# A change to a kernel

A Trainium2 kernel in raw Bass. Each change is traced through the code before it is run; then its result is given, and at the end why.

## The inputs

From the reference program:

~~~python
D_MODEL = 1024
BATCH = 1
SEQ = 512
DEPTH = 1
GRID_W = 64
CTX_LEN = 256
GLA_HEADS = 4
GLA_DK = 64
GLA_DV = 128
GLA_KEY = GLA_HEADS * GLA_DK
GLA_VAL = GLA_HEADS * GLA_DV
GLA_RANK = 16
GLA_CHUNK = 64
GATE_NORMALIZER = 16.0
POOL_WINDOWS = (2, 4, 8, 16)
POOL_GROUPS = 4
POOL_CH = 128
POOL_WIDTH = POOL_GROUPS * POOL_CH
N_BRANCHES = 2
N_EXPERTS = 16
D_EXPERT = 1024
EC_CAPACITY = 2
EPS = 1e-6
CTX_COLS = (GLA_KEY, GLA_VAL, GLA_RANK, GLA_RANK)
N_CTX_COLS = GLA_KEY + GLA_VAL + 2 * GLA_RANK
ALL_COLS = (N_CTX_COLS, GLA_KEY, GLA_VAL, POOL_WIDTH, N_BRANCHES * D_MODEL)
D_IN = N_CTX_COLS + GLA_KEY + GLA_VAL + POOL_WIDTH + N_BRANCHES * D_MODEL
DEPTH_2 = 2
HEAD_DIM = 64
ROPE_THETA = 10000.0
NORM_EPS = 1e-6
QUERY_BLOCK = 128
N_MEM = 256
SWA_HEADS = 8
SWA_KV_HEADS = 2
SWA_WINDOW = 128
NSA_HEADS = 8
NSA_KV_GROUPS = 2
NSA_CMP_BLOCK = 32
NSA_CMP_STRIDE = 16
NSA_SEL_BLOCK = 64
NSA_N_SEL = 16
NSA_WINDOW = 512
NSA_FORCE_BONUS = 1e4
MLA_HEADS = 8
N_BRANCH = 3
def setup_inputs(seed=0):
    out = dict(first_inputs(seed))
    for name, value in second_inputs(seed + 1).items():
        if name != "x":
            out[name + "_2"] = value
    return out
def setup_inputs(seed=0):
    import zlib
    import numpy as np
    out = dict(_drawn_inputs(seed))
    spreads = {}
    factors = {'ctx': 2.72,
     'c_ctx': 3.761,
     'norm1_g': 6.382,
     'norm2_g': 7.023,
     'b_decay': 6.935,
     'gla_norm_g': 8.0,
     'swa_sinks_2': 5.187,
     'nsa_pe_k_2': 8.0,
     'nsa_pe_v_2': 2.712,
     'mla_q_norm_2': 4.65,
     'mla_kv_norm_2': 2.802,
     'norm_xattn_2': 3.425}
    for name, (base, spread) in spreads.items():
        noise = np.random.default_rng([zlib.crc32(name.encode()), seed]).standard_normal(out[name].shape)
        drawn = base * np.exp(spread * noise) if base else spread * noise
        out[name] = jnp.asarray(drawn.astype(out[name].dtype))
    for name, factor in factors.items():
        out[name] = (out[name] * factor).astype(out[name].dtype)
    return out
~~~

## The kernel

This version passes the check below. Parts that the changes do not touch are left out, as marked.

~~~python
from collections import namedtuple
from contextlib import ExitStack
import concourse.bass as bass
from concourse import mybir
import numpy as np
F32 = mybir.dt.float32
I32 = mybir.dt.int32
U32 = mybir.dt.uint32
ALU = mybir.AluOpType
ACT = mybir.ActivationFunctionType
AX = mybir.AxisListType
P = 128
T, D, CTX, MEM = 512, 1024, 256, 256
KD, TT = D // P, T // P
# ... lines 15 to 18 left out
LAYERS = 2
# ... lines 20 to 23 left out
NFF = FF // P
MLA_D, MLA_R, MLA_C = 96, 384, 256
EPS = 1e-6
MASKED = -1e30
SLOT = 8
RING = 8
# ... lines 30 to 39 left out
SLOTS_ONE, SLOTS_EXPERT, SLOTS_LAYER = slots_of(TILES_ONE), TILES_EXPERT // SLOT, slots_of(TILES_LAYER)
SLOTS_MEM = TILES_MEM // SLOT
MEM_PAIRS = (1, 2, 3, 4)
EXPERT = [entry for pair in range(E // 2) for step in range(6)
# ... lines 44 to 46 left out
LAYER_AT = [SLOTS_ONE + len(EXPERT), SLOTS_ONE + len(EXPERT) + SLOTS_LAYER]
# ... lines 48 to 52 left out
    first = [(SLOTS_ONE + i) % RING for i in range(RING)]
# ... lines 54 to 57 left out
    last, before, count, used = {}, [], [], {}
    for s, p in enumerate(place):
        before.append(last.get(p))
        last[p] = s
# ... lines 62 to 64 left out
PLACE, BEFORE, LANDINGS = ring_places()
def numbered(stages):
    first, n = {}, 0
    for name, count in stages:
        first[name] = n
# ... lines 70 to 85 left out
LATE_AFTER = ([f"pool{g}" for g in range(4)] + ["k0", "k2", "r", "q0", "q1"]
              + [f"pm{t}_{i}" for t in range(3) for i in range(2)] + ["pm3_0"])
LATE_AT = dict(zip(LATE_AFTER, LATE))
# ... lines 89 to 109 stand in the diff
    for key, nk in ([(("m", 0), KD), ("rms_2", KD), ("rms_f1", KD)]
                    + [((name, l), nk) for l in range(LAYERS)
# ... lines 112 to 119 left out
    at, n = {}, 0
    for name, width in parts:
        at[name] = (n, width)
# ... lines 123 to 151 left out
    add = np.full((TT, P, CB), MASKED / 10, np.float32)
# ... lines 153 to 180 left out
def two_blocks(nc, stream, xT_d, ctxT_d, memT_d, pos_d, cst_d, cs1_d, cse_d, inv_d, pr1_d, pr2_d, out_d):
    ctx = ExitStack()
    with ctx:
        def sb(name, shape, dt=F32):
            return ctx.enter_context(nc.sbuf_tensor(name, shape, dt))
        def sem(name):
            return ctx.enter_context(nc.semaphore(name))
# ... lines 188 to 198 left out
        bank = ctx.enter_context(nc.psum_tensor("bank", [P, 8, 512], F32))
        ARENA = 28112
        arena = sb("arena", [P, ARENA])
# ... lines 202 to 211 left out
        cs1 = carve(N_CS1)
        c2 = carve(KD * 32, "p (k c) -> p k c", k=KD)
        hc = carve(2048, "p (k t) -> p k t", k=KD)
# ... lines 215 to 238 left out
        posi = y[:, 7, :].bitcast(I32)
        yflat = y[:, :, :].rearrange("p k t -> p (k t)")
        inv = yflat[:, 0:2048].rearrange("p (g t) -> p g t", g=4)
        pT = yflat[:, 2048:4096].rearrange("p (g t) -> p g t", g=4)
        H2 = T // 2
# ... lines 244 to 266 left out
        hmb = yflat[:, 0:2048].rearrange("p (k t) -> p k t", k=KD)
        kvb = y[:, 4:6, :]
        mem0 = yexp.rearrange("p b n -> p (b n)").rearrange("p (k t) -> p k t", k=KD)
# ... lines 270 to 283 left out
        def slot_tile(p):
            return ring[:, p, :] if p < RING else more[:, p - RING, :] if p < RING + MORE else lent[p - RING - MORE]
# ... lines 286 to 288 left out
        Q = carve(4096, "p (m t) -> p m t", m=8)
        K = carve(4096, "p (m t) -> p m t", m=8)
# ... lines 291 to 293 left out
        lat = carve(3072, "p (m t) -> p m t", m=6)
        OT = carve(2048, "p (m t) -> p m t", m=4)
        probs_from = where[0]
        probs = carve(3 * 2 * T, "p (b g n) -> p b g n", b=3, g=2)
        probsT = carve(2 * 2 * T, "p (b g n) -> p b g n", b=2, g=2)
        turn_from = where[0]
        turn1 = carve(T)
        turn2 = carve(T)
        rot = carve(2 * T, "p (b n) -> p b n", b=2)
# ... lines 303 to 307 left out
        shifted = [K[:, 2:4, :], K[:, 4:6, :]]
# ... lines 309 to 313 left out
        xfold = [lat[:, 2 * i:2 * i + 2, :].rearrange("p m t -> p (m t)") for i in range(3)] + [carve(4 * H2)]
        xfold = [a.rearrange("p (k t) -> p k t", k=4) for a in xfold]
        pflat = probs.rearrange("p b g n -> p (b g n)")
        gate_sums = [pflat[:, 512 * i:512 * i + 512] for i in range(4)]
        branch_sums = [pflat[:, 2048 + 256 * i:2048 + 256 * i + 256] for i in range(4)]
        xg = arena[:, probs_from + 1024:probs_from + 1024 + 4096].rearrange("p (k t) -> p k t", k=KD)
# ... lines 320 to 325 stand in the diff
        out_sums = [a.rearrange("p (g n) -> p g n", g=2) for a in (V[:, 0:1024], V[:, 1024:2048])]
        out_sums += [rot, pflat[:, 0:1024].rearrange("p (g n) -> p g n", g=2)]
        parts = [first_parts, Parts(xfold, gate_sums, branch_sums, branch4, ofold, oq, yfold, out_sums)]
# ... lines 329 to 342 left out
        hq = h[:, :, :].rearrange("p (u k) (v t) -> p u k v t", u=2, v=2)
        hfold = yflat.rearrange("p (i k t) -> p i k t", i=4, k=4)
        gate4 = sig[:, :, :].rearrange("p b t -> p (b t)")
        first2 = rstd[:, 0, :].rearrange("p (g t) -> p g t", g=2)
# ... lines 347 to 353 left out
        def p2(name, i=None):
            o, w = PR2[name]
            return pr2[:, o:o + w] if i is None else pr2[:, o + i:o + i + 1]
        def ce_(name):
            o, w = CSE[name]
# ... lines 359 to 372 stand in the diff
# ... lines 373 to 415 left out
        kc_copied = sem("kc_copied")
# ... lines 417 to 423 stand in the diff
# ... lines 424 to 429 left out
# ... lines 430 to 435 stand in the diff
        class Numbers:
            def __init__(self, first, made_sem, taken_sem, base, shift=0, fixed=None):
                self.first, self.made_sem, self.taken_sem = first, made_sem, taken_sem
                self.base, self.shift, self.fixed = base, shift, fixed or {}
            def no(self, name, t=0):
                return self.first[name] + t
            def bank(self, n):
                return bank[:, self.fixed.get(n, BANK0 + (self.base + n + self.shift) % BANKS), :]
            def wait_made(self, eng, n):
                eng.wait_ge(self.made_sem, self.base + n + 1)
            def wait_taken(self, eng, n):
                eng.wait_ge(self.taken_sem, self.base + n + 1)
# ... lines 448 to 549 left out
        def _(pe):
# ... lines 551 to 554 left out
                def tile(self, n=1):
                    s = self.pos // SLOT
                    assert (self.pos + n - 1) // SLOT == s
                    if s == self.seen:
                        pe.wait_ge(landed[PLACE[s]], 16 * LANDINGS[s])
                        self.seen += 1
                    a = slot_tile(PLACE[s])[:, (self.pos % SLOT) * P:(self.pos % SLOT + n) * P]
                    self.pos += n
                    return a
                def need(self, s):
                    while self.seen <= s:
                        pe.wait_ge(landed[PLACE[self.seen]], 16 * LANDINGS[self.seen])
                        self.seen += 1
                def done(self):
                    if self.held:
                        return
                    n = self.pos // SLOT - self.back
                    self.back += n
                    self.owed += n
# ... lines 574 to 579 left out
            def mm(out, lhsT, rhs, start, stop, loose=False, free=True):
                ins = pe.matmul(out, lhsT, rhs, start=start, stop=stop, skip_group_check=loose)
                if W.owed and free and not stop:
                    ins.then_inc(slot_read, W.owed)
                    W.owed = 0
                return ins
            def begin(n):
                if N[0].base + n >= BANKS:
                    N[0].wait_taken(pe, n - BANKS)
                return N[0].bank(n)
            def gemm(n, rhs, nk, width=T, m=P, normed=None):
                b = begin(n)
                for k in range(nk):
                    if normed is not None:
                        pe.wait_ge(normed[0], normed[1] + k + 1)
                    ins = mm(b[0:m, 0:width], W.tile(), rhs(k), k == 0, k == nk - 1)
                ins.then_inc(N[0].made_sem, 1)
                W.done()
            def token_part(n, quads, lhs, ks, width):
                for k in ks:
                    ins = mm(N[0].bank(n)[:, 0:width], lhs(k), quads[k][:, 0:width], k == 0, k == len(quads) - 1)
                if ks[-1] == len(quads) - 1:
                    ins.then_inc(N[0].made_sem, 1)
# ... lines 603 to 610 left out
            def ms_sum(key, width=T):
# ... lines 612 to 619 left out
                mm(bank[:, MS_BANK, 0:width], c_("ones"), sq[:, 1, 0:width], False, True).then_inc(ms_made, 1)
            def product(b, lhs, rhs, count, first, told, after=None):
                for k in range(count):
                    ins = mm(b[:, 0:H2], lhs(k), rhs(k), first and k == 0, k == count - 1, loose=True)
# ... lines 624 to 629 stand in the diff
                W.need(s0)
# ... lines 631 to 636 left out
            def merge(e):
                xfold, gate_sums, branch_sums, _, ofold, oq, _, _ = parts[min(e, 1)]
                for i in range(4):
                    s0 = MERGE_AT[e] + 3 * i
# ... lines 641 to 645 left out
                    tiles = lambda f, u: (lambda k: slot_tile(PLACE[s0 + f])[:, P * (4 * u + k):P * (4 * u + k + 1)])
                    otiles = lambda f, u: (lambda k: slot_tile(PLACE[s0 + 2])
                                           [:, P * (4 * f + 2 * u + k):P * (4 * f + 2 * u + k + 1)])
                    sums = lambda j: (lambda k: gate_sums[j][:, P * k:P * k + P])
                    osums = lambda j: (lambda k: branch_sums[j][:, P * k:P * k + P])
                    if i:
                        pe.wait_ge(mhead_made, q)
                        product(bank[:, 0, :], tiles(0, 0), lambda k: hq[:, 0, k, 0, :], 4, True, mprod_made)
                    if e == 0 and i == 0:
# ... lines 655 to 661 stand in the diff
                    product(bank[:, 1, :], sums(1), lambda k: xfold[1][:, k, :], 4, True, mprod_made)
# ... lines 663 to 1157 left out
            for l in range(LAYERS):
# ... lines 1159 to 1227 left out
                N[0].wait_taken(pe, no("a_fm", 4))
# ... lines 1229 to 1238 stand in the diff
                    w = W.tile()
                    for i, r in enumerate((slice(0, 64), slice(64, P))):
# ... lines 1241 to 1248 stand in the diff
                ins.then_inc(cmp_made, 1)
                for g in range(2):
# ... lines 1251 to 1261 stand in the diff
                        N[0].wait_taken(pe, no("b_f2", 1))
# ... lines 1263 to 1269 stand in the diff
                    if s == 2:
                        ins.then_inc(made2, 1)
                        W.done()
# ... lines 1273 to 1282 stand in the diff
                ins.then_inc(parts_made, 1)
                W.done()
                pe.wait_ge(lat_normed, 2 * l + 1)
# ... lines 1286 to 1294 stand in the diff
                pe.wait_ge(parts_copied, l + 2)
                mm(b[0:64, :], c_("turn"), turn1, True, True).then_inc(made2, 1)
# ... lines 1297 to 1300 left out
                for i in range(2):
# ... lines 1302 to 1308 stand in the diff
                def mla_ready(s):
# ... lines 1310 to 1318 left out
                        mla_tile("key", 2)
# ... lines 1320 to 1324 left out
                        mla_tile("key", 3)
# ... lines 1326 to 1354 left out
        def _(act):
# ... lines 1356 to 1358 left out
            def norm_squares(key, src, width=T, ready=None, tiles=None):
                i, sq0, add0, nk = NORMS[key]
                for k in range(nk) if tiles is None else tiles:
                    if ready is not None:
                        ready(k)
                    if k >= 2:
                        act.wait_ge(added, add0 + k - 1)
                    act.activation(sq[:, min(k, 1), 0:width], src(k), ACT.Square).then_inc(squared, 1)
# ... lines 1367 to 1379 left out
            act.drain()
# ... lines 1381 to 1383 left out
            act.wait_ge(loaded_x, 16)
# ... lines 1385 to 1404 stand in the diff
# ... lines 1405 to 1450 left out
            def merge_gates(e, between=None):
                for i in range(4):
# ... lines 1453 to 1462 left out
                    act.wait_ge(mpart_taken, 11 * q + 10)
                    act.activation(gate4[:, H2:4 * H2], gate4[:, H2:4 * H2], ACT.Sigmoid).then_inc(mtail_made, 1)
# ... lines 1465 to 1467 left out
# ... lines 1468 to 1481 stand in the diff
                act.activation(kv0[:, MEM * j:MEM * j + MEM], bank[:, j, 0:MEM], ACT.Copy).then_inc(kv_taken, 1)
# ... lines 1483 to 1546 left out
            for l in range(LAYERS):
# ... lines 1548 to 1588 left out
                if l:
                    act.wait_ge(x_made, l * KD + 1)
# ... lines 1591 to 1604 stand in the diff
                    rotated("a_fm", j, range(4))
                    if l == 0 and j:
                        norm_squares("rms_f1", lambda k: x[:, k, :], tiles=((0, 1), (2,), (3,), (4, 5, 6, 7))[j - 1])
                attend(0)
# ... lines 1609 to 1622 stand in the diff
                act.activation(cmp_hid4[64:P, :, :, 0:NCMP], bank[:, 0, :][64:P, 0:2 * NCMP]
                               .rearrange("p (g t c) -> p g t c", g=2, t=1).to_broadcast([64, 2, 4, NCMP]), ACT.Silu)
                act.drain().then_inc(cmp_silu, 1)
                for j in range(2):
                    rotated("b_f1", j, range(4))
# ... lines 1628 to 1636 stand in the diff
                N.wait_taken(act, no("b_f2", 1))
# ... lines 1638 to 1644 left out
                norm_squares(("x", l), lambda k: x[:, k, :],
                             ready=lambda k: act.wait_ge(opart_taken, 14 * (2 * l + 2 + k // 4) + 11 + k % 4))
# ... lines 1647 to 1673 left out
        def _(pool):
# ... lines 1675 to 1681 stand in the diff
                src, at, lo = u, 0, 0
                s = 1
                lo, hi = 0, 80
                while s < w:
# ... lines 1686 to 1690 left out
                    src, at, s = dst, 1 - at, 2 * s
# ... lines 1692 to 1701 left out
                src, at, s, lo, hi = base[0], 1, 1, 0, 24
                while s < w:
# ... lines 1704 to 1707 left out
                    pool.drain()
                    src, at, s = dst, 1 - at, 2 * s
                out = pT[:, g, :].rearrange("p (r c) -> p r c", r=ROWS)
# ... lines 1711 to 1716 stand in the diff
                    pool.wait_ge(squared, sq0 + k + 1)
                    if k > 1:
# ... lines 1719 to 1724 stand in the diff
            N = Numbers(ONE, made1, taken1, 0, 0, ONE_FIXED)
            n1 = N.no
            def take(N, n, out, src=None, m=P, width=512):
                N.wait_made(dve, n)
                dve.tensor_copy(out, N.bank(n)[0:m, 0:width] if src is None else src).then_inc(N.taken_sem, 1)
            def norm(src, dst, gain, slot_, nk, width=T, shift=None, inc=None):
                for k in range(nk):
                    ins = dve.scalar_tensor_tensor(out=dst(k), in0=src(k), scalar=gain(k), in1=rstd[:, slot_, 0:width],
                                                   op0=ALU.mult, op1=ALU.mult)
                    if shift is None and inc is not None:
                        ins.then_inc(inc, 1)
                if shift is not None:
                    dr()
                    for k in range(nk):
                        ins = dve.tensor_scalar(dst(k), dst(k), shift(k), None, ALU.add)
                        if inc is not None:
                            ins.then_inc(inc, 1)
# ... lines 1742 to 1836 left out
            def pool_merge(t, gate):
                n = n1(f"pm{t}", 1)
# ... lines 1839 to 1845 stand in the diff
# ... lines 1846 to 1908 left out
            def fold_input(step, xfold):
                (b11, b12), (b21, b22) = [[hq[:, u, :, v, :] for v in range(2)] for u in range(2)]
                if step in (2, 3):
                    dr()
                return dve.tensor_tensor(xfold[(0, 2, 1, 3)[step]], (b12, b22, b22, b21)[step],
                                         (b11, b12, xfold[0], xfold[1])[step], ALU.subtract)
# ... lines 1915 to 1977 left out
                    def onto(out, add, bank_):
                        dve.tensor_tensor(out, add, bank[:, bank_, 0:H2], ALU.add).then_inc(mpart_taken, 1)
# ... lines 1980 to 2165 left out
            dve.tensor_scalar(slot, slot, 1.0, None, ALU.subtract).then_inc(slot_made, 1)
# ... lines 2167 to 2180 stand in the diff
            MAGIC = 12582912.0
# ... lines 2182 to 2216 left out
            for pair in range(E // 2):
# ... lines 2218 to 2225 left out
                        spread(pair - 1)
# ... lines 2227 to 2233 stand in the diff
                for half in range(2):
# ... lines 2235 to 2243 left out
            for l in range(LAYERS):
                N = Numbers(LAYS[l][0], made2, taken2, LAY_BASE[l], LAY_SHIFT[l], LAY_FIXED)
                no = N.no
# ... lines 2247 to 2264 stand in the diff
                    def told(ins):
# ... lines 2266 to 2370 left out
                attend(0, lambda s: v_taken({1: 1, 5: 2, 10: 3}[s]) if s in (1, 5, 10) else None)
# ... lines 2372 to 2384 stand in the diff
                        win = bass.AP(tensor=src.tensor, offset=src.offset, ap=[list(src.ap[0]), [2, 16], [16, NCMP]])
                        ins = dve.tensor_tensor(cmpb[i][:, :, g, :], win, p2(name).rearrange("p (m o) -> p m o", o=1)
# ... lines 2387 to 2399 stand in the diff
# ... lines 2400 to 2406 left out
                def b_between(s):
                    n, i, at = no("b_f2", 1), 3, ROT["b_f2"] + 1
                    if s == 0:
                        b_tile("b_f2", 0)
# ... lines 2411 to 2415 left out
                    if s == 5:
# ... lines 2417 to 2419 left out
                        dve.tensor_tensor(Q[:, 4 + i, :], turn1, turn2, ALU.add).then_inc(taken2, 1)
# ... lines 2421 to 2432 stand in the diff
                        take(N, n, K[:, i, :])
# ... lines 2434 to 2452 left out
                dve.wait_ge(rot_made, l * N_ROT + ROT["kr"] + 1)
                dve.tensor_tensor(K[0:32, 4, :], N.bank(n)[0:32, :], cosM[0:32, :], ALU.mult)
                dve.tensor_tensor(turn2[0:32, :], rot[0:32, ROT["kr"] % 2, :], sinM[0:32, :], ALU.mult).then_inc(taken2, 1)
                dr()
# ... lines 2457 to 2463 stand in the diff
                def mla_between(s):
# ... lines 2465 to 2474 stand in the diff
                out_round(1 + l, 0)
# ... lines 2476 to 2621 left out
ROTATIONS = [("a_fm", 5), ("b_f0", 2), ("b_f1", 2), ("b_f2", 2), ("kr", 1)]
ROT, N_ROT = numbered(ROTATIONS)
ROTATED = [(name, j) for name, n in ROTATIONS for j in range(n)]
G_LAYER = 2
MERGE_SLOT, OUT_SLOT = (9, 31, 54), 66
MERGE_AT = [FIRST_MERGE] + [LAYER_AT[l] + MERGE_SLOT[b] for l in range(LAYERS) for b in range(3)]
OUT_AT = [FIRST_OUT] + [LAYER_AT[l] + OUT_SLOT for l in range(LAYERS)]
FF_AT = [LAYER_AT[0] + FF_SLOT, LAYER_AT[1] + FF_SLOT]
def weight_stream(w):
    stream = np.zeros((SLOTS, P, SLOT * P), np.float32)
    at = [0]
    def put(block, tiles=1):
# ... lines 2634 to 2645 left out
        at[0] = slots * SLOT
# ... lines 2647 to 2653 left out
        if after in LATE_AT:
# ... lines 2655 to 2807 left out
    p2 = np.zeros((LAYERS, P, N_PR2), np.float32)
# ... lines 2809 to 2824 left out
    p1, p2 = small_weights(w)
# ... lines 2826 to 2839 left out
~~~

## The check

Each version is built for the chip and then run in the instruction-level simulator with its race detector on. The run must end, and the outputs must be finite and agree with the reference within bounds. A version can fail by a data race, a semaphore race, a deadlock, NaN or inf, wrong values, a read of memory that it has not written, or a refusal by the build. The simulator fills memory that was never written with NaN and refuses most reads of bytes that still belong to an earlier tile.

## Change 1, to the kernel above

~~~diff
--- before.py
+++ after.py
@@ -89,21 +89,31 @@
 FIRST_MERGE, FIRST_OUT = SLOTS_ONE - SLOTS_MEM - 8 - 12, SLOTS_ONE - SLOTS_MEM - 8
 LAYS = [numbered([(name, n) for name, n in [
     ("a_fm", 5), ("v", 4),
-    ("kcvc", 2), ("b_f0", 2), ("b_f1", 2), ("b_f2", 2),
-    ("lat", 5), ("mla", 4), ("kr", 1), ("mla_", 12),
+    ("b_f2", 2),
+    ("lat", 1), ("mla", 4), ("kr", 1), ("mla_", 12),
     ("xq", 4), ("xo", 8),
     ("gu", 4)]]) for l in range(LAYERS)]
 LAY_BASE = [0, LAYS[0][1]]
-LAY_SHIFT = [-(LAY_BASE[l] + LAYS[l][0]["b_f2"]) % 3 for l in range(LAYERS)]
 MLA_TILES = [("rope", 0), ("swapped", 0), ("rope", 1), ("swapped", 1), ("nope", 0), ("nope", 1), ("nope", 2), ("nope", 3),
              ("key", 0), ("key", 1), ("value", 0), ("value", 1), ("key", 2), ("value", 2), ("value", 3), ("key", 3)]
 MLA = {tile: ("mla", i) if i < 4 else ("mla_", i - 4) for i, tile in enumerate(MLA_TILES)}
-LAY_FIXED = {LAYS[0][0]["v"] + 1: 6, LAYS[0][0]["v"] + 2: 7, LAYS[0][0]["v"] + 3: 6, LAYS[0][0]["b_f2"] + 1: 7}
+LAY_SHIFT = [(1 - LAY_BASE[l] - LAYS[l][0]["mla_"] - 4) % 3 for l in range(LAYERS)]
+LAY_FIXED = {LAYS[0][0]["b_f2"]: 5, LAYS[0][0]["v"] + 1: 6, LAYS[0][0]["v"] + 2: 7, LAYS[0][0]["v"] + 3: 6, LAYS[0][0]["b_f2"] + 1: 7}
 LAY_FIXED.update({LAYS[0][0][MLA[tile][0]] + MLA[tile][1]: b for tile, b in ((("value", 2), 6), (("value", 3), 7), (("key", 3), 6))})
 BANKS = 3
 BANK0 = 5
 MS_BANK = 4
 Parts = namedtuple("Parts", "xfold gate_sums branch_sums branch4 ofold oq yfold out_sums")
+SEVEN = [("kcvc", (5, 6, 7), 1), ("b_f0", (2, 3, 4), 2), ("b_f1", (5, 6, 7), 2), ("lat0", (2, 6, 7), 0), ("lat1", (1, 3, 4), 0)]
+SEVEN_SLOT = {"kcvc": 21, "b_f0": 23, "b_f1": 27, "lat0": 43, "lat1": 45}
+def seven_table():
+    at, products, takes = {}, 0, 0
+    for l in range(LAYERS):
+        for name, banks, finished in SEVEN:
+            at[name, l] = (len(at), products, takes, banks)
+            products, takes = products + 7, takes + 6 + finished
+    return at
+SEVEN_AT = seven_table()
 TWO_SUMS = ("rms_2", "final")
 def norm_table():
     out, squares, adds = {}, 0, 0
@@ -320,6 +330,15 @@
         ofold = probsT.rearrange("p b g n -> p (b g n)").rearrange("p (i k t) -> p i k t", i=4, k=2)
         oq = OT.rearrange("p (u k) (v t) -> p u k v t", u=2, v=2)
         yq = y[:, :, :].rearrange("p (u k) (v t) -> p u k v t", u=2, v=2)
+        stage = [pflat[:, 1024 * (i + 1):1024 * (i + 2)].rearrange("p (j t) -> p j t", j=2) for i in range(2)]
+        latent = [Q[:, 6, :], Q[:, 7, :], K[:, 5, :], K[:, 6, :], K[:, 7, :]]
+        tile_sums = lambda a: [a[:, 512 * i:512 * i + 512] for i in range(4)]
+        flat = lambda a: a.rearrange("p m t -> p (m t)")
+        seven_sums = {"kcvc": tile_sums(flat(Q[:, 4:8, :])), "b_f0": tile_sums(flat(OT)),
+                      "b_f1": tile_sums(probsT.rearrange("p b g n -> p (b g n)")),
+                      "lat0": tile_sums(flat(Q[:, 0:4, :])), "lat1": tile_sums(flat(K[:, 0:4, :]))}
+        seven_out = {"kcvc": [stage[0][:, j, :] for j in range(2)], "b_f0": [stage[1][:, j, :] for j in range(2)],
+                     "b_f1": [stage[0][:, j, :] for j in range(2)], "lat0": latent[0:2], "lat1": latent[2:4]}
         branch4 = arena[:, turn_from:turn_from + 2 * T]
         yfold = [a.rearrange("p m t -> p (m t)").rearrange("p (k t) -> p k t", k=4)
                  for a in (K[:, 0:2, :], K[:, 2:4, :], Q[:, 0:2, :], Q[:, 2:4, :])]
@@ -359,14 +378,11 @@
             return cse[:, o:o + w]
         landed = [sem(f"landed{i}") for i in range(WIDE)]
         slot_read = sem("slot_read")
-        loaded_x, loaded_ctx, loaded_cst, loaded_cs1 = sem("loaded_x"), sem("loaded_ctx"), sem("loaded_cst"), sem("loaded_cs1")
+        loaded_x, loaded_cst = sem("loaded_x"), sem("loaded_cst")
         loaded_pr1 = sem("loaded_pr1")
         late_made, late_copied, late_turned = sem("late_made"), sem("late_copied"), sem("late_turned")
-        loaded_inv = sem("loaded_inv")
-        loaded_moe = sem("loaded_moe")
-        loaded_pos = sem("loaded_pos")
+        loaded_scan, loaded_moe, loaded_late = sem("loaded_scan"), sem("loaded_moe"), sem("loaded_late")
         loaded_pr2 = sem("loaded_pr2")
-        loaded_mem = sem("loaded_mem")
         made1, taken1 = sem("made1"), sem("taken1")
         made2, taken2 = sem("made2"), sem("taken2")
         c2_zero, c2_ready = sem("c2_zero"), sem("c2_ready")
@@ -417,7 +433,7 @@
         h2k_made, h2k_taken = sem("h2k_made"), sem("h2k_taken")
         kr_made = sem("kr_made")
         kv_made, kv_taken, kv_stored, loaded_kv = sem("kv_made"), sem("kv_taken"), sem("kv_stored"), sem("loaded_kv")
-        loaded_hmb, hmb_made, kvb_made, kvb_taken = sem("loaded_hmb"), sem("hmb_made"), sem("kvb_made"), sem("kvb_taken")
+        hmb_made, kvb_made, kvb_taken = sem("hmb_made"), sem("kvb_made"), sem("kvb_taken")
         kvb_stored = [sem("kvb_stored0"), sem("kvb_stored1")]
         xx_made = sem("xx_made")
         hid_made, cmp_made, cmp_taken = sem("hid_made"), sem("cmp_made"), sem("cmp_taken")
@@ -430,6 +446,8 @@
         xfold_made, ofold_made, yfold_made = sem("xfold_made"), sem("ofold_made"), sem("yfold_made")
         mprod_made, mpart_taken, msnap_made = sem("mprod_made"), sem("mpart_taken"), sem("msnap_made")
         msum_made, mhead_made, mtail_made = sem("msum_made"), sem("mhead_made"), sem("mtail_made")
+        seven_made, seven_taken = sem("seven_made"), sem("seven_taken")
+        seven_snap, seven_sum = sem("seven_snap"), sem("seven_sum")
         oprod_made, opart_taken, osum_made = sem("oprod_made"), sem("opart_taken"), sem("osum_made")
         out_sem = sem("out_sem")
         out_ready = sem("out_ready")
@@ -624,6 +642,34 @@
                     if after is not None:
                         after(k)
                 ins.then_inc(told, 1)
+            def seven(name, l):
+                q, made0, taken0, (one, six, five) = SEVEN_AT[name, l]
+                s0 = LAYER_AT[l] + SEVEN_SLOT[name]
+                xf, sums_ = parts[1].xfold, seven_sums[name]
+                assert W.pos == s0 * SLOT
+                W.need(s0 + 1)
+                tiles = lambda f, u: (lambda k: slot_tile(PLACE[s0 + f])[:, P * (4 * u + k):P * (4 * u + k + 1)])
+                sums = lambda j: (lambda k: sums_[j][:, P * k:P * k + P])
+                product(bank[:, one, :], tiles(0, 0), lambda k: hq[:, 0, k, 0, :], 4, True, seven_made)
+                pe.wait_ge(seven_sum, 4 * q + 2)
+                product(bank[:, six, :], sums(1), lambda k: xf[1][:, k, :], 4, True, seven_made)
+                product(bank[:, five, :], sums(0), lambda k: xf[0][:, k, :], 4, True, seven_made)
+                pe.wait_ge(seven_snap, q + 1)
+                product(bank[:, one, :], tiles(0, 1), lambda k: hq[:, 1, k, 0, :], 4, False, seven_made)
+                pe.wait_ge(seven_sum, 4 * q + 3)
+                pe.wait_ge(seven_taken, taken0 + 1)
+                product(bank[:, six, :], sums(2), lambda k: xf[2][:, k, :], 4, False, seven_made)
+                pe.wait_ge(seven_sum, 4 * q + 4)
+                W.pos += SLOT
+                W.done()
+                pe.wait_ge(seven_taken, taken0 + 2)
+                product(bank[:, five, :], sums(3), lambda k: hq[:, 1, k, 1, :], 4, False, seven_made)
+                pe.wait_ge(seven_taken, taken0 + 4)
+                product(bank[:, six, :], tiles(1, 1), lambda k: xf[3][:, k, :], 4, False, seven_made)
+                W.pos += SLOT
+                W.done()
+            def seven_wait(name, l, n):
+                pe.wait_ge(seven_taken, SEVEN_AT[name, l][2] + n)
             def merge_head(e):
                 s0, q = MERGE_AT[e], 4 * e
                 assert W.pos == s0 * SLOT
@@ -655,7 +701,7 @@
                         pe.wait_ge(xfold_early, 1)
                         pe.wait_ge(o_made, 2)
                     elif e:
-                        pe.wait_ge(xfold_made, 1 + 2 * ((e - 1) // 3) + 1 + ((e - 1) % 3 == 2))
+                        pe.wait_ge(xfold_made, 2 + (e - 1) // 3)
                     pe.wait_ge(msum_made, 3 * q + 1)
                     if q:
                         pe.wait_ge(mpart_taken, 11 * (q - 1) + 10)
@@ -1229,10 +1275,9 @@
                 attend(0, values=v_values, behind=v_behind)
                 merge(1 + 3 * l)
                 pe.wait_ge(mpart_taken, 11 * (4 * (1 + 3 * l) + 3) + 9)
-                gemm(no("kcvc", 0), xh, KD)
-                gemm(no("kcvc", 1), xh, KD)
-                for j in range(2):
-                    gemm(no("b_f0", j), xh, KD)
+                seven("kcvc", l)
+                pe.wait_ge(mpart_taken, 11 * (4 * (1 + 3 * l) + 3) + 11)
+                seven("b_f0", l)
                 b = bank[:, 0, :]
                 pe.wait_ge(blocks_made, l + 1)
                 for m in range(16):
@@ -1241,8 +1286,7 @@
                         ins = mm(b[r, 0:2 * NCMP], w[:, r], cmpb[i][:, m, :, :], m == 0, m == 15, loose=True)
                 ins.then_inc(hid_made, 1)
                 W.done()
-                for j in range(2):
-                    gemm(no("b_f1", j), xh, KD)
+                seven("b_f1", l)
                 pe.wait_ge(cmp_silu, l + 1)
                 for g, r in enumerate((slice(0, 64), slice(64, P))):
                     ins = mm(bank[r, 1, 0:CB], p2("w2k")[0:64, 0:64], cmp_hid[0:64, g, :], True, True, loose=True)
@@ -1251,11 +1295,12 @@
                     ins = mm(bank[:, 2, 64 * g:64 * g + 64], cmp_hid4[64:P, g, :, :].rearrange("p t c -> p (t c)"),
                              p2("w2v")[64:P, 64:P], True, True, loose=True)
                 ins.then_inc(cmp_made, 1)
+                seven_wait("b_f1", l, 3)
                 gemm(no("b_f2", 0), xh, KD)
                 pe.wait_ge(cmp_taken, l + 1)
                 def b_ready(s):
                     if s in (0, 2):
-                        N[0].wait_taken(pe, no("b_f1", s // 2))
+                        seven_wait("b_f1", l, 7 + s // 2)
                     if s == 2:
                         N[0].wait_taken(pe, no("b_f2", 0))
                     if s == 6:
@@ -1263,7 +1308,7 @@
                 def b_behind(s):
                     n = no("b_f2", 1)
                     if s == 0:
-                        N[0].wait_taken(pe, no("b_f1", 1))
+                        seven_wait("b_f1", l, 6)
                     if s < 3:
                         for k in ((0, 1, 2), (3, 4, 5), (6, 7))[s]:
                             ins = mm(N[0].bank(n), W.tile(), xh(k), k == 0, k == KD - 1)
@@ -1273,10 +1318,16 @@
                 attend(1, ready=b_ready, behind=b_behind)
                 merge(2 + 3 * l)
                 pe.wait_ge(mpart_taken, 11 * (4 * (2 + 3 * l) + 3) + 9)
-                for j in range(5):
-                    gemm(no("lat", j), xh, KD)
-                    if j == 3:
+                seven("lat0", l)
+                pe.wait_ge(mpart_taken, 11 * (4 * (2 + 3 * l) + 3) + 11)
+                seven("lat1", l)
+                b = begin(no("lat"))
+                for k in range(KD):
+                    if k == 4:
                         ms_sum(("q", l))
+                    ins = mm(b, W.tile(), xh(k), k == 0, k == KD - 1)
+                ins.then_inc(made2, 1)
+                W.done()
                 for k in range(KD):
                     group = slice(32 * (k % 4), 32 * (k % 4) + 32)
                     ins = mm(bank[group, 0, :], W.tile()[:, 0:32], xh(k), k < 4, k >= 4, loose=True)
@@ -1286,9 +1337,9 @@
                 def mla_tile(kind, i):
                     n = no(*MLA[kind, i])
                     if kind == "key":
-                        gemm(n, lambda k: lat[:, 3 + k, :], 2)
+                        gemm(n, lambda k: latent[3 + k], 2)
                     else:
-                        gemm(n, lambda k: lat[:, k, :], 3)
+                        gemm(n, lambda k: latent[k], 3)
                 for kind, i in MLA_TILES[0:4]:
                     mla_tile(kind, i)
                 b = begin(no("kr", 0))
@@ -1302,7 +1353,7 @@
                     mla_tile("key", i)
                 value_quads = [W.tile(4) for _ in range(2)]
                 def value_tile(m):
-                    token_part(no(*MLA["value", m]), value_quads, lambda k: lat[:, 3 + k, P * m:P * m + P], range(2), 512)
+                    token_part(no(*MLA["value", m]), value_quads, lambda k: latent[3 + k][:, P * m:P * m + P], range(2), 512)
                 W.held = True
                 def mla_taken(kind, i):
                     N[0].wait_taken(pe, no(*MLA[kind, i]))
@@ -1385,20 +1436,20 @@
             act.wait_ge(loaded_cst, 16)
             for i, (src, width) in enumerate(((x, T), (hc, CTX))):
                 if i:
-                    act.wait_ge(loaded_ctx, 16)
+                    act.wait_ge(loaded_x, 32)
                 for k in range(KD):
                     if KD * i + k >= 2:
                         act.wait_ge(x_summed, KD * i + k - 1)
                     act.activation(sq[:, k % 2, 0:width], src[:, k, :], ACT.Square).then_inc(x_squared, 1)
                     if i == 0 and k == 4:
-                        act.dma_start(hc, ctxT_d).then_inc(loaded_ctx, 16)
+                        act.dma_start(hc, ctxT_d).then_inc(loaded_x, 16)
                 act.wait_ge(x_summed, KD * i + KD)
                 act.activation(rstd[:, i, 0:width], bank[:, 3 + i, 0:width], ACT.Ln, bias=c_("eps"), scale=1.0 / D)
                 act.drain()
                 act.activation(rstd[:, i, 0:width], rstd[:, i, 0:width], ACT.Exp, scale=-0.5).then_inc(rstd_made, 1)
             N.wait_made(act, n1("adaT"))
-            act.dma_start(yflat[:, 0:2048], inv_d).then_inc(loaded_inv, 16)
-            act.dma_start(cs1, cs1_d).then_inc(loaded_cs1, 16)
+            act.dma_start(yflat[:, 0:2048], inv_d).then_inc(loaded_scan, 16)
+            act.dma_start(cs1, cs1_d).then_inc(loaded_scan, 16)
             def pool_gate(t, out):
                 N.wait_made(act, n1(f"pm{t}", 0))
                 if 2 <= t < 7:
@@ -1468,14 +1519,14 @@
             merge_gates(0)
             act.wait_ge(mpart_taken, 44)
             act.dma_start(cse, cse_d).then_inc(loaded_moe, 16)
-            act.dma_start(mem0, memT_d).then_inc(loaded_mem, 16)
-            act.wait_ge(loaded_mem, 16)
+            act.dma_start(mem0, memT_d).then_inc(loaded_moe, 16)
+            act.wait_ge(loaded_moe, 32)
             norm_squares(("m", 0), lambda k: mem0[:, k, :], MEM)
             norm_root(("m", 0), 1, D, MEM)
             norm_squares("rms_2", lambda k: x[:, k, :], ready=lambda k: act.wait_ge(opart_taken, 14 * (k // 4) + 11 + k % 4))
             act.wait_ge(oprod_made, 28)
-            act.dma_start(posi, pos_d).then_inc(loaded_pos, 16)
-            act.dma_start(hmb, memT_d).then_inc(loaded_hmb, 16)
+            act.dma_start(posi, pos_d).then_inc(loaded_late, 16)
+            act.dma_start(hmb, memT_d).then_inc(loaded_late, 16)
             norm_root("rms_2", 0, D)
             for j in range(4):
                 act.wait_ge(kv_made, j + 1)
@@ -1591,14 +1642,24 @@
                     act.dma_start(pr2, pr2_d[l]).then_inc(loaded_pr2, 16)
                     norm_squares(("mix", l), lambda k: x[:, k, :], ready=lambda k: act.wait_ge(x_made, l * KD + k + 1))
                     norm_root(("mix", l), 0, D)
+                def turned_before(at):
+                    name, j = ROTATED[at]
+                    if (name, l) in SEVEN_AT:
+                        act.wait_ge(seven_taken, SEVEN_AT[name, l][2] + 7 + j)
+                    else:
+                        N.wait_taken(act, no(name, j))
                 def rotated(name, j, quarters, told=True):
-                    n, at = no(name, j), ROT[name] + j
-                    N.wait_made(act, n)
+                    at = ROT[name] + j
+                    if (name, l) in SEVEN_AT:
+                        act.wait_ge(seven_taken, SEVEN_AT[name, l][2] + 6)
+                        src = seven_out[name][j]
+                    else:
+                        N.wait_made(act, no(name, j))
+                        src = N.bank(no(name, j))
                     if at >= 2:
-                        N.wait_taken(act, no(*ROTATED[at - 2]))
+                        turned_before(at - 2)
                     for q in quarters:
-                        ins = act.activation(rot[32 * (q ^ 1):32 * (q ^ 1) + 32, at % 2, :],
-                                             N.bank(n)[32 * q:32 * q + 32, :], ACT.Copy)
+                        ins = act.activation(rot[32 * (q ^ 1):32 * (q ^ 1) + 32, at % 2, :], src[32 * q:32 * q + 32, :], ACT.Copy)
                     if told:
                         ins.then_inc(rot_made, 1)
                 for j in range(5):
@@ -1609,14 +1670,21 @@
                 N.wait_taken(act, no("v", 3))
                 act.activation(sgate, vtok[:, :, 384:408], ACT.Sigmoid).then_inc(sgate_made, 1)
                 merge_gates(1 + 3 * l, lambda i: norm_root("rms_f1", 1, D) if l == 0 and i == 1 else None)
-                n = no("kcvc", 0)
-                N.wait_made(act, n)
+                def snapshot(name):
+                    q, made0, taken0, (one, six, five) = SEVEN_AT[name, l]
+                    act.wait_ge(seven_made, made0 + 1)
+                    act.activation(first2[:, q % 2, :], bank[:, one, 0:H2], ACT.Copy).then_inc(seven_snap, 1)
+                snapshot("kcvc")
+                act.wait_ge(seven_taken, SEVEN_AT["kcvc", l][2] + 6)
+                src = seven_out["kcvc"][0]
                 for g in range(2):
-                    act.activation(shifted[0][0:64, g, :], N.bank(n)[64 * g:64 * g + 64, :], ACT.Copy)
-                    ins = act.activation(shifted[0][64:P, g, 0:T - 1], N.bank(n)[64 * g:64 * g + 64, 1:T], ACT.Copy)
+                    act.activation(shifted[0][0:64, g, :], src[64 * g:64 * g + 64, :], ACT.Copy)
+                    ins = act.activation(shifted[0][64:P, g, 0:T - 1], src[64 * g:64 * g + 64, 1:T], ACT.Copy)
                 ins.then_inc(kc_copied, 1)
+                snapshot("b_f0")
                 for j in range(2):
                     rotated("b_f0", j, range(4))
+                snapshot("b_f1")
                 act.wait_ge(hid_made, l + 1)
                 act.activation(cmp_hid[0:64, :, 0:NCMP], bank[:, 0, :][0:64, 0:2 * NCMP]
                                .rearrange("p (g c) -> p g c", g=2), ACT.Silu)
@@ -1628,9 +1696,16 @@
                 rotated("b_f2", 0, range(4))
                 attend(1, lambda s: rotated("b_f2", 1, range(2 * s - 4, 2 * s - 2), s == 3) if s in (2, 3) else None)
                 merge_gates(2 + 3 * l)
-                norm_squares(("q", l), lambda k: lat[:, k, :], ready=lambda k: N.wait_taken(act, no("lat", k)))
+                def latent_ready(k):
+                    if k == 4:
+                        N.wait_taken(act, no("lat"))
+                    else:
+                        act.wait_ge(seven_taken, SEVEN_AT[f"lat{k // 2}", l][2] + 6)
+                snapshot("lat0")
+                snapshot("lat1")
+                norm_squares(("q", l), lambda k: latent[k], ready=latent_ready)
                 norm_root(("q", l), 0, MLA_R)
-                norm_squares(("kv", l), lambda k: lat[:, 3 + k, :], ready=lambda k: N.wait_taken(act, no("lat", 3 + k)))
+                norm_squares(("kv", l), lambda k: latent[3 + k], ready=lambda k: latent_ready(3 + k))
                 act.wait_ge(parts_made, l + 2)
                 act.activation(turn1, bank[:, 0, :], ACT.Copy).then_inc(parts_copied, 1)
                 norm_root(("kv", l), 1, MLA_C)
@@ -1675,7 +1750,7 @@
             pool.memset(c2, 0.0).then_inc(c2_zero, 1)
             pool.memset(poolreg, 0.0)
             pool.drain().then_inc(pool_zero, 1)
-            pool.wait_ge(loaded_inv, 16)
+            pool.wait_ge(loaded_scan, 32)
             for g, w in enumerate(WINDOWS):
                 pool.wait_ge(pool_in, g + 1)
                 u = pu[g].rearrange("p (r c) -> p r c", r=ROWS)
@@ -1711,6 +1786,23 @@
                 pool.tensor_tensor(out, src[:, 8:16, :], inv[:, g, :].rearrange("p (r c) -> p r c", r=ROWS), ALU.mult)
                 pool.drain()
                 pool.tensor_tensor(out, out, u[:, :, 8:72], ALU.subtract).then_inc(pooled, 1)
+            def tile_sums_made(l):
+                for name, _, _ in SEVEN:
+                    q, made0, taken0, _ = SEVEN_AT[name, l]
+                    s0 = LAYER_AT[l] + SEVEN_SLOT[name]
+                    last = 4 * (1 + 3 * l + name.startswith("lat")) + 3
+                    pool.wait_ge(mprod_made, 14 * last + (14 if name[0] == "b" else 1))
+                    for s in (s0, s0 + 1):
+                        pool.wait_ge(landed[PLACE[s]], 16 * LANDINGS[s])
+                    first, second = slot_tile(PLACE[s0]), slot_tile(PLACE[s0 + 1])
+                    a11, a12, a21, a22 = first[:, 0:512], first[:, 512:1024], second[:, 0:512], second[:, 512:1024]
+                    sums_ = seven_sums[name]
+                    pool.tensor_tensor(sums_[0], a21, a22, ALU.add).then_inc(seven_sum, 1)
+                    pool.drain()
+                    pool.tensor_tensor(sums_[1], sums_[0], a11, ALU.subtract).then_inc(seven_sum, 1)
+                    pool.tensor_tensor(sums_[2], a11, a21, ALU.subtract).then_inc(seven_sum, 1)
+                    pool.drain()
+                    pool.tensor_tensor(sums_[3], a12, sums_[1], ALU.subtract).then_inc(seven_sum, 1)
             for key, (i, sq0, add0, nk) in NORMS.items():
                 width = MEM if key[0] == "m" else T
                 for k in range(1, nk - 1 if key in TWO_SUMS else nk):
@@ -1719,6 +1811,8 @@
                         pool.wait_ge(added, add0 + k - 1)
                     pool.tensor_tensor(sq[:, 0, 0:width], sq[:, 0, 0:width], sq[:, 1, 0:width], ALU.add
                                        ).then_inc(added, 1)
+                if key in ("rms_f1", ("mix", 1)):
+                    tile_sums_made(0 if key == "rms_f1" else 1)
         @block.vector
         def _(dve):
             dr = dve.drain
@@ -1839,7 +1933,7 @@
                 N.wait_made(dve, n)
                 dve.wait_ge(gates_made, t + 1)
                 dve.tensor_tensor(y[:, t, :], gate, N.bank(n), ALU.mult).then_inc(taken1, 2)
-            dve.wait_ge(loaded_cs1, 16)
+            dve.wait_ge(loaded_scan, 32)
             chain_a(0)
             chain_b(0)
             for j in range(2):
@@ -2167,14 +2261,14 @@
             take(N, n1("slotT"), slot_tok,
                  src=N.bank(n1("slotT"))[:, 0:TT * E].rearrange("p (m e) -> p m e", m=TT))
             dr()
-            dve.wait_ge(loaded_moe, 16)
+            dve.wait_ge(loaded_moe, 32)
             for m in range(TT):
                 dve.tensor_tensor(selx[:, m, :, :],
                                   slot_tok[:, m, :].rearrange("p (e c) -> p e c", c=1).to_broadcast([P, E, CAP]),
                                   ce_("iota").rearrange("p (e c) -> p e c", e=1).to_broadcast([P, E, CAP]),
                                   ALU.is_equal).then_inc(sel_ready, 1)
             posf = y[:, 6, :]
-            dve.wait_ge(loaded_pos, 16)
+            dve.wait_ge(loaded_late, 32)
             dve.tensor_copy(posf, posi)
             dr()
             TWO_PI = 2 * np.pi
@@ -2227,7 +2321,7 @@
                 if pair < 2:
                     angles(pair)
                 if pair == 0:
-                    dve.wait_ge(loaded_hmb, 16)
+                    dve.wait_ge(loaded_late, 32)
                     norm(lambda k: hmb[:, k, :], lambda k: hmb[:, k, :], lambda k: p1("gmem1", k), 1, KD, MEM, inc=hmb_made)
                 if pair == E // 2 - 1:
                     choose(pair)
@@ -2247,18 +2341,40 @@
                 ub = l * N_UNITS
                 def wait_root(name):
                     dve.wait_ge(rstd_made, NORMS[(name, l)][0] + 3)
+                def seven(name):
+                    q, made0, taken0, (one, six, five) = SEVEN_AT[name, l]
+                    first = first2[:, q % 2, :]
+                    G = [t[:, H2 * v:H2 * v + H2] for t in seven_out[name] for v in range(2)]
+                    made = lambda n: dve.wait_ge(seven_made, made0 + n)
+                    def onto(out, add, b_):
+                        dve.tensor_tensor(out, add, bank[:, b_, 0:H2], ALU.add).then_inc(seven_taken, 1)
+                    dve.wait_ge(seven_snap, q + 1)
+                    made(2)
+                    onto(G[1], first, six)
+                    made(3)
+                    onto(G[3], first, five)
+                    made(4)
+                    dve.tensor_copy(G[0], bank[:, one, 0:H2]).then_inc(seven_taken, 1)
+                    made(5)
+                    onto(G[3], G[3], six)
+                    made(6)
+                    onto(G[1], G[1], five)
+                    made(7)
+                    onto(G[2], first, six)
+                    dr()
                 def turned_tile(name, j, out, cos_, sin_, factor=1.0, low=0, raw=None):
-                    n = no(name, j)
                     at = ROT[name] + j
+                    src, told = ((seven_out[name][j], seven_taken) if (name, l) in SEVEN_AT else
+                                 (N.bank(no(name, j)), taken2))
                     dve.wait_ge(rot_made, l * N_ROT + at + 1)
                     if raw is not None:
-                        dve.tensor_scalar(raw, N.bank(n), factor, None, ALU.mult)
+                        dve.tensor_scalar(raw, src, factor, None, ALU.mult)
                     first = turn1 if low == 0 else out
-                    dve.scalar_tensor_tensor(out=first, in0=N.bank(n), scalar=factor, in1=cos_, op0=ALU.mult, op1=ALU.mult)
+                    dve.scalar_tensor_tensor(out=first, in0=src, scalar=factor, in1=cos_, op0=ALU.mult, op1=ALU.mult)
                     dve.scalar_tensor_tensor(out=turn2[low:P, :], in0=rot[low:P, at % 2, :], scalar=factor,
                                              in1=sin_[low:P, :], op0=ALU.mult, op1=ALU.mult)
                     dr()
-                    dve.tensor_tensor(out[low:P, :], first[low:P, :], turn2[low:P, :], ALU.add).then_inc(taken2, 1)
+                    dve.tensor_tensor(out[low:P, :], first[low:P, :], turn2[low:P, :], ALU.add).then_inc(told, 1)
                     dr()
                 def attend(sec, between=None):
                     us = SECTION[sec]
@@ -2372,13 +2488,12 @@
                 g0 = l * G_LAYER + 8
                 merge_start(l, 0)
                 merge_pairs(1 + 3 * l)
-                n = no("kcvc", 1)
-                N.wait_made(dve, n)
+                seven("kcvc")
+                src = seven_out["kcvc"][1]
                 for g in range(2):
-                    dve.tensor_copy(shifted[1][0:64, g, :], N.bank(n)[64 * g:64 * g + 64, :])
-                    ins = dve.tensor_copy(shifted[1][64:P, g, 0:T - 1], N.bank(n)[64 * g:64 * g + 64, 1:T])
-                dve.wait_ge(kc_copied, l + 1)
-                dr().then_inc(taken2, 2)
+                    dve.tensor_copy(shifted[1][0:64, g, :], src[64 * g:64 * g + 64, :])
+                    dve.tensor_copy(shifted[1][64:P, g, 0:T - 1], src[64 * g:64 * g + 64, 1:T])
+                dr()
                 def blocks(i, name):
                     for g in range(2):
                         src = shifted[i][:, g, :]
@@ -2387,13 +2502,17 @@
                                                 .to_broadcast([P, 16, NCMP]), ALU.add)
                     return ins
                 blocks(1, "pev")
+                dve.wait_ge(kc_copied, l + 1)
                 blocks(0, "pek").then_inc(blocks_made, 1)
+                dr().then_inc(seven_taken, 1)
                 def b_tile(name, j):
                     i = (2 * int(name[-1]) + j + 4) % 6
                     turned_tile(name, j, Q[:, 4 + i, :] if i < 4 else K[:, i - 4, :], cosT, sinT,
                                 HD ** -0.5 if i < 4 else 1.0, raw=Q[:, i, :] if i < 4 else None)
+                seven("b_f0")
                 for j in range(2):
                     b_tile("b_f0", j)
+                seven("b_f1")
                 for j in range(2):
                     b_tile("b_f1", j)
                 dve.wait_ge(cmp_made, 2 * l + 1)
@@ -2421,12 +2540,12 @@
                 attend(1, b_between)
                 merge_start(l, 1)
                 merge_pairs(2 + 3 * l)
-                for j in range(4):
-                    take(N, no("lat", j), lat[:, j, :])
+                seven("lat0")
+                seven("lat1")
                 wait_root("q")
-                norm(lambda k: lat[:, k, :], lambda k: lat[:, k, :], lambda k: p2("qn", k), 0, 3)
+                norm(lambda k: latent[k], lambda k: latent[k], lambda k: p2("qn", k), 0, 3)
                 dr().then_inc(lat_normed, 1)
-                take(N, no("lat", 4), lat[:, 4, :])
+                take(N, no("lat"), latent[4])
                 def mla_take(kind, i):
                     n = no(*MLA[kind, i])
                     if kind == "key":
@@ -2457,7 +2576,7 @@
                 dve.tensor_tensor(K[0:32, 4, :], K[0:32, 4, :], turn2[0:32, :], ALU.add)
                 dr().then_inc(kr_made, 1)
                 wait_root("kv")
-                norm(lambda k: lat[:, 3 + k, :], lambda k: lat[:, 3 + k, :], lambda k: p2("kvn", k), 1, 2)
+                norm(lambda k: latent[3 + k], lambda k: latent[3 + k], lambda k: p2("kvn", k), 1, 2)
                 dr().then_inc(lat_normed, 1)
                 for tile in MLA_TILES[4:10]:
                     mla_take(*tile)
@@ -2465,10 +2584,6 @@
                     if s < 3:
                         for tile in MLA_TILES[10 + 2 * s:12 + 2 * s]:
                             mla_take(*tile)
-                    if s in (4, 5, 6, 7):
-                        ins = fold_input(s - 4, xfold)
-                        if s == 7:
-                            ins.then_inc(xfold_made, 1)
                 attend(2, mla_between)
                 merge_start(l, 2)
                 merge_pairs(3 + 3 * l)
~~~

### Trace

1. The hunks in order.
- Tables: `kcvc`, `b_f0`, `b_f1` and four `lat` tiles leave `LAYS`; `LAY_SHIFT` and `LAY_FIXED` change; `SEVEN` and `SEVEN_AT` are new.
- Views: `stage`, `latent`, `seven_sums`, `seven_out` over probs, probsT, OT, Q, K.
- Semaphores: load counters merged into `loaded_x`, `loaded_scan`, `loaded_moe`, `loaded_late`; four `seven_*` added.
- PE: `seven`, a new `xfold_made` count, call sites, the `lat` loop, latent operands.
- Activation: load waits, `turned_before`, `rotated`, `snapshot`, latent squares.
- Pool: the load wait, `tile_sums_made` after two norms.
- Vector: load waits, `seven`, `turned_tile`, blocks order, latents, the second fold removed.

2. Merged loads. Can `loaded_x` 16 be met by ctx? The ctx DMA is issued at `k == 4`, after Activation passed `act.wait_ge(loaded_x, 16)`, so x has landed by then. `loaded_scan`, `loaded_moe` and `loaded_late` each take two DMAs, and every printed wait is 32, the full total. The Trainium skill's DMA page warns that two DMAs in flight can fill one another's partial count; a wait for the sum avoids that.

3. Slot numbers. Merge at 9 takes 12 slots, giving 21 (kcvc), 23 (b_f0), 25 for 16 compression tiles, 27 (b_f1), 29 and 30 (b_f2), 31 merge, 43 (lat0), 45 (lat1), 47 `lat`. `SEVEN_SLOT` matches the assert. `need(s0+1)` moves `seen`, and the two `W.pos += SLOT` follow.

4. Algebra. Pool forms S1=a21+a22, S2=S1-a11, S3=a11-a21, S4=a12-S2. The folds are T1=b12-b11, T3=b22-b12, T2=b22-T1, and xf3=b21-T2. G0 = a11·b11+a12·b21. G1 = P1+S2·T2, then +S1·T1+S4·b22. G3 = P1+S1·T1, then +S2·T2+S3·T3. G2 = P1+S2·T2+S3·T3+a22·xf3. These are the four Strassen-Winograd blocks. Slot layout (k 0..3, then 4..7, one output tile per slot) is that of the former gemm, so the stream needs no change.

5. Counts. kcvc: 7 products, 6+1 takes (the extra is `dr().then_inc(seven_taken, 1)`). b_f0 and b_f1: 6+2, through `told`. lat: 6+0. Bases for layer 0 takes: 0, 7, 15, 23, 29; layer 1 starts at 35. For b_f1 tile 0 `turned_before` waits 15+7, after its sum. One engine increments each semaphore.

6. Banks inside `seven`. Six is rewritten after take 1 and again after take 4; five after take 2; one after `seven_snap`. The takes in order are six, five, one, six, five, six, so each reuse follows its read. b_f1 reuses 5, 6, 7 after `blocks_made`, which follows all kcvc takes. b_f2 0 in bank 5 waits b_f1 take 3; b_f2 1 in bank 7 waits take 6. mla 0 in bank 6 follows `lat_normed`, which follows lat0 and lat1.

7. Rotation of banks. New numbers: v 5..8, b_f2 9, lat 11, mla 12, kr 16, mla_ 17. Shifts are (1-21)%3=1 and (1-45-21)%3=1, so the bank is 5+(g+1)%3 across both layers, continuous. lat takes 5, mla 6, 7, 5, 6, kr 7, mla_ 5, as formerly (n=27 gave 5). v 0 moves from bank 7 to 5. Does attend(0) write bank 5 before v 0 is taken? `v_taken` covers tiles 1 to 3 inside attend, so v 0 appears to be taken earlier on VectorE; attend's banks are left out. This stays open but shows no failure.

8. Banks shared with merges. b_f0 (2,3,4) and lat1 (1,3,4) wait for take 11 of the last quarter. lat0 uses bank 2 after take 9 only; the bank of takes 10 and 11 is partly left out, though `pe.wait_ge(mpart_taken, 11 * (q - 1) + 10)` before rewriting bank 1 suggests take 10 reads bank 1.

9. `first2` slots. lat0 in layer 0 has q=3, slot 1, so can `snapshot` overwrite a value still read? `merge_gates` on Activation waits `11 * q + 10` before the tail sigmoid, and the gate quarters need their sums by then. `norm_root(("q", l), 0, ...)` overwrites rstd slot 0 only after squares of latent 2, which wait lat1 take 6. Closed.

10. Stages and sums. stage[0] is rewritten by b_f1 after `dve.wait_ge(kc_copied, l + 1)`. Probs of attend(1) overlay stage[0]: PE waits `cmp_taken`, and VectorE waits `cmp_made` only after both b_f1 tiles; the `cmp_taken` line itself is left out. OT and probsT sums wait product 14 of the last quarter, so PE has finished `oq` and `ofold`. lat sums in Q[0:4] and K[0:4] wait a merge product after attend(1). Latents Q6, Q7, K5..K7 miss the yfold tiles, and K4 holds kr.

11. Ring reads by Pool. Pool waits `landed`; PE releases a slot only after `seven_sum` 4q+4. Pool's own dependent sums have drains. Can Pool stall a norm? The q norm follows rms_f1 or mix, and its squares need the seven results first, so there is no cycle.

12. xfold. `lat` is no longer overwritten, so one fold serves merges 1..3: waits 2,2,2,3,3,3 match one increment per layer.

13. Same-engine read on VectorE. `onto(G[3], first, five)` then copy G[0], then `onto(G[3], G[3], six)` with no drain. PE's product 5 waits only take 1, so no semaphore orders take 2 before the re-read. The Trainium skill's VectorE page says one intervening Vector instruction removes the stale read; the copy intervenes, and the `made(4)` and `made(5)` waits add time. G[1] is ordered by take 1 through PE. Values are therefore sound, while a strict detector could still object.

14. Weighing. Counts, algebra, slots and most bank reuses close. The riskiest new access is the undrained G[3] re-read, closed in value by the intervening `dve.tensor_copy(G[0], ...)`; next is v 0 in bank 5. Neither is a certain failure, so a pass is forecast with some risk of a data race.

Verdict before the run: it passes the check (chance of passing: 66 in 100).

### Result

The version failed with a data race.

~~~text
RaceCondition: Single-core race (core 0)
READ(arena) without proper synchronization with prior op WRITE(arena) which is DVE instruction #816, but this READ is only synchronized with DVE instructions through #815.
Prior Instruction I-16662 : DVE TensorTensor wait:S[seven_made]>=3 out=[dt.float32@arena_set+19533:[[28112, 128], [1, 256]]] in=[dt.float32@rstd_set:[[1024, 128], [1, 256]], dt.float32@bank_set+3584:[[4096, 128], [1, 256]]] op=AluOpType.add  update:S[seven_taken]++1
Current Instruction I-16666 : DVE TensorTensor wait:S[seven_made]>=5 out=[dt.float32@arena_set+19533:[[28112, 128], [1, 256]]] in=[dt.float32@arena_set+19533:[[28112, 128], [1, 256]], dt.float32@bank_set+3072:[[4096, 128], [1, 256]]] op=AluOpType.add  update:S[seven_taken]++1
~~~

## Trying a fix

Step 13 found this access. DVE #816 is I-16662, `onto(G[3], first, five)`; I-16666, `onto(G[3], G[3], six)`, reads arena_set+19533 synchronized only through #815. The intervening `dve.tensor_copy` is no ordering, contrary to that step's weighing. The re-read needs a drain before it.

~~~diff
--- before.py
+++ after.py
@@ -2356,4 +2356,5 @@
                     made(4)
                     dve.tensor_copy(G[0], bank[:, one, 0:H2]).then_inc(seven_taken, 1)
+                    dr()
                     made(5)
                     onto(G[3], G[3], six)
~~~

The drain completes the G[3] write before its re-read in all ten calls of `seven`. G[1] is re-read after `made(6)`, whose product waited for `taken0 + 2`, so it needs nothing more. No semaphore count or memory total changes, and the drain waits on no other engine. The remaining risk is a fault hidden behind this first message, chiefly v 0 in bank 5, the `first2` slots, or bank 2 shared between the merge and lat0. Chance of passing: 77 in 100.

The patched version failed with a data race.

~~~text
RaceCondition: Single-core race (core 0)
WRITE(rstd) without proper synchronization with prior op READ(rstd) which is DVE instruction #1124, but this WRITE is only synchronized with DVE instructions through #1123.
Prior Instruction I-17246 : DVE TensorTensor wait:S[mprod_made]>=168 out=[dt.float32@arena_set+23373:[[28112, 128], [1, 256]]] in=[dt.float32@rstd_set+256:[[1024, 128], [1, 256]], dt.float32@bank_set+1536:[[4096, 128], [1, 256]]] op=AluOpType.add  update:S[mpart_taken]++1
Current Instruction I-13388 : ACT Activation wait:S[seven_made]>=22 out=[dt.float32@rstd_set+256:[[1024, 128], [1, 256]]] in=[dt.float32@bank_set+1024:[[4096, 128], [1, 256]], 0, 1, 0] func=ActivationFunctionType.Copy  update:S[seven_snap]++1
~~~

### A second try, on top of the first

The first fault is gone and another, hidden by it, now shows. The count `mprod_made` 168 is 14·12, product 14 of quarter 11 in merge 2. DVE #1124 is that quarter's take 11, reading rstd_set+256, slot 1 of `first2`. I-13388 is lat0's snapshot: `seven_made` 22 is 21+1, and q=3 selects slot 1. Activation's last `mpart_taken` wait was 11q+10, so take 11 stays uncounted; PE waits only take 9 before `seven("lat0", l)`. The new `snapshot` lacks that order. In layer 1, kcvc has q=5, also slot 1, after quarter 19. A repair has to count take 11 before each first snapshot after a merge. A wait on Activation suffices and leaves PE's early product alone.

~~~diff
--- before.py
+++ after.py
@@ -1675,4 +1675,5 @@
                     act.wait_ge(seven_made, made0 + 1)
                     act.activation(first2[:, q % 2, :], bank[:, one, 0:H2], ACT.Copy).then_inc(seven_snap, 1)
+                act.wait_ge(mpart_taken, 11 * (4 * (1 + 3 * l) + 3) + 11)
                 snapshot("kcvc")
                 act.wait_ge(seven_taken, SEVEN_AT["kcvc", l][2] + 6)
@@ -1702,4 +1703,5 @@
                     else:
                         act.wait_ge(seven_taken, SEVEN_AT[f"lat{k // 2}", l][2] + 6)
+                act.wait_ge(mpart_taken, 11 * (4 * (2 + 3 * l) + 3) + 11)
                 snapshot("lat0")
                 snapshot("lat1")
~~~

For layer 0 the waits are 88 and 132, the last takes of merges 1 and 2, so #1124 is counted. Vector reaches them before its own `seven`, and their gates were issued earlier on Activation, so no cycle should arise. Later snapshots follow a take 6 or use the slot already cleared by these waits. Remaining risks are a hidden overlap in later code, the latents or tile sums against left-out parts, and layer 1. Chance of passing: 71 in 100.

The patched version passed the check.

The pass confirms the drain and the waits together; neither wait was tested alone, and nothing ran on a chip. For the check the two patches together cure both faults and keep the change. The drain answers the race detector, since the copy already stands between the write and the re-read; the waits supply an order between engines that was absent. Try 2 says "before each first snapshot after a merge", which is more than the slots ask: kcvc in layer 0 (q=0) and lat0 in layer 1 (q=8) use slot 0. There the waits likely add order that is not needed.

## Why change 1 failed

The check asks for a drain or a covering semaphore count between a Vector write and a later re-read, even on one engine. `G[1]` had that cover through PE's wait on `taken0 + 2`; `G[3]` had none. Before the change these tiles came from `gemm` and Vector kept no partial sum of them.

The Trainium skill's VectorE page says a same-engine read-after-write is not safe by itself, yet one intervening Vector op removed the stale read in its measurement. The copy intervenes, so that measurement gives no reason to expect a stale value here.

The second run shows the other rule: before one engine overwrites a buffer, its waits must cover the last read by another engine, directly or through a third engine that has waited for it. A count one short, with no such other path, leaves that read unordered. Before the change, `first2` had no snapshot between these merges in the printed lines.

On a chip. Only the checker objects to the `G[3]` re-read; by the code and the pages no harm to the result on a chip follows from it (not run).

The trace in hindsight. Step 13 reached the exact pair, computed that "PE's product 5 waits only take 1", and then called the values sound because "the copy intervenes", while granting that "a strict detector could still object". It judged the chip and let that stand for the check, which includes a race detector. The printed code showed the habit required: `turned_tile` places `dr()` before re-reading its own output, as does `norm` where it adds a shift, and `seven` did so only after take 6. Step 14 then ranked this access the riskiest, yet called it "closed in value" and forecast a pass with no ordering line found.

Step 9 is wrong as well. It named lat0 in layer 0 and slot 1, then closed the reuse of `first2` by Activation's wait on `11 * q + 10`, one short of the 11 takes of a quarter. The second run reports exactly that read as uncovered. Step 8 had already noted that lat0 starts after take 9 only, but asked just about banks. The patched version adds Activation waits for all 11 takes before both snapshots. The counts of step 5, such as layer 1 takes starting at 35, hold up.

To carry over. When a Vector sequence re-reads its own partial sum, find the drain, or the semaphore path whose count covers that very write. An intervening Vector op may save the value on trn2, but it did not order the access for this race detector. When another engine overwrites a shared buffer, check that its own wait, or a chain of waits through a third engine, counts the last read and not just the one before it.
